# Shorter reciprocal square root on Vector, and the post-norm residual add shared between Vector and GpSimd with one ready semaphore per column half

A Trainium2 kernel in raw Bass, reviewed for correctness before it was run.

## The reference

~~~python
import jax, jax.numpy as jnp
from jax import lax
import numpy as np
D_MODEL = 1024
BATCH = 1
SEQ = 256
DEPTH = 2
HEAD_DIM = 64
ROPE_DIM = HEAD_DIM // 4
ROPE_THETA = 500000.0
NORM_EPS = 1e-6
NEG = -1e30
BAND_BLOCK = 128
MAX_POS_OFFSET = 4096
NSA_HEADS = D_MODEL // HEAD_DIM
NSA_KV_HEADS = 4
NSA_GROUP = NSA_HEADS // NSA_KV_HEADS
CMP_BLOCK = 32
CMP_STRIDE = 16
CMP_HIDDEN = 4 * HEAD_DIM
SEL_BLOCK = 64
SEL_TOPN = 8
FORCE_SCORE = 1e4
WIN = 512
NSA_Q_CHUNK = 64
NSA_IN = NSA_HEADS * HEAD_DIM + 6 * NSA_KV_HEADS * HEAD_DIM + 3 * NSA_HEADS
DIL_PATTERNS = ((128, 1), (512, 4), (2048, 16))
N_DIL = len(DIL_PATTERNS)
DIL_HEADS = D_MODEL // HEAD_DIM
DIL_IN = N_DIL * 3 * DIL_HEADS * HEAD_DIM
D_FF = ((8 * D_MODEL + 3 * 256 - 1) // (3 * 256)) * 256
N_NSA_LAYERS = (DEPTH + 1) // 2
N_DIL_LAYERS = DEPTH // 2
kernel_name = 'hybrid_nsa_dilated_swiglu_trunk'
def rmsnorm(x, g):
    xf = x.astype(jnp.float32)
    y = xf * lax.rsqrt(jnp.mean(xf * xf, axis=-1, keepdims=True) + NORM_EPS)
    return (y * g.astype(jnp.float32)).astype(x.dtype)
def rope_tables(positions):
    inv = ROPE_THETA ** (-jnp.arange(0, ROPE_DIM, 2, dtype=jnp.float32) / ROPE_DIM)
    ang = positions.astype(jnp.float32)[..., None] * inv
    return jnp.cos(ang)[:, :, None, :], jnp.sin(ang)[:, :, None, :]
def partial_rope(x, cos, sin):
    half = ROPE_DIM // 2
    x1 = x[..., :half].astype(jnp.float32)
    x2 = x[..., half:ROPE_DIM].astype(jnp.float32)
    rot = jnp.concatenate([x1 * cos - x2 * sin, x2 * cos + x1 * sin], axis=-1).astype(x.dtype)
    return jnp.concatenate([rot, x[..., ROPE_DIM:]], axis=-1)
def banded_attention(q, k, v, max_dist):
    n, L, hkv, g, dh = q.shape
    nb = -(-L // BAND_BLOCK)
    Lp = nb * BAND_BLOCK
    kw = BAND_BLOCK + max_dist
    qp = jnp.pad(q, ((0, 0), (0, Lp - L), (0, 0), (0, 0), (0, 0)))
    kp = jnp.pad(k, ((0, 0), (max_dist, Lp - L), (0, 0), (0, 0)))
    vp = jnp.pad(v, ((0, 0), (max_dist, Lp - L), (0, 0), (0, 0)))
    qb = qp.reshape(n, nb, BAND_BLOCK, hkv, g, dh).swapaxes(0, 1)
    rel = jnp.arange(BAND_BLOCK)[:, None] + max_dist - jnp.arange(kw)[None, :]
    band = (rel >= 0) & (rel <= max_dist)
    scale = dh ** -0.5
    def block(args):
        c, qc = args
        start = c * BAND_BLOCK
        kc = lax.dynamic_slice_in_dim(kp, start, kw, axis=1)
        vc = lax.dynamic_slice_in_dim(vp, start, kw, axis=1)
        kpos = start - max_dist + jnp.arange(kw)
        mask = band & (kpos >= 0)[None, :]
        s = jnp.einsum('nqhgd,nkhd->nhgqk', qc, kc).astype(jnp.float32) * scale
        s = jnp.where(mask, s, NEG)
        m = jnp.max(s, axis=-1, keepdims=True)
        p = jnp.exp(s - m)
        l = jnp.sum(p, axis=-1, keepdims=True)
        o = jnp.einsum('nhgqk,nkhd->nqhgd', (p / l).astype(vc.dtype), vc)
        lse = (m + jnp.log(l))[..., 0].transpose(0, 3, 1, 2)
        return o, lse
    o, lse = lax.map(block, (jnp.arange(nb), qb))
    o = o.swapaxes(0, 1).reshape(n, Lp, hkv, g, dh)[:, :L]
    lse = lse.swapaxes(0, 1).reshape(n, Lp, hkv, g)[:, :L]
    return o, lse
def nsa_mixer(a, cos, sin, w_in, cmp_pos, cmp_wk1, cmp_wk2, cmp_wv1, cmp_wv2, w_o):
    B, S, _ = a.shape
    H, HK, G, DH = NSA_HEADS, NSA_KV_HEADS, NSA_GROUP, HEAD_DIM
    dq, dkv = H * DH, HK * DH
    scale = DH ** -0.5
    proj = a @ w_in
    q = proj[..., :dq].reshape(B, S, H, DH)
    kv = proj[..., dq:dq + 6 * dkv].reshape(B, S, 6, HK, DH)
    k_cmp, v_cmp, k_sel, v_sel, k_win, v_win = [kv[:, :, i] for i in range(6)]
    gates = jax.nn.sigmoid(proj[..., dq + 6 * dkv:].astype(jnp.float32)).reshape(B, S, 3, HK, G)
    q_grp = q.reshape(B, S, HK, G, DH)
    q_rot = partial_rope(q, cos, sin).reshape(B, S, HK, G, DH)
    k_sel = partial_rope(k_sel, cos, sin)
    k_win = partial_rope(k_win, cos, sin)
    pos = jnp.arange(S)
    n_cmp = (S - CMP_BLOCK) // CMP_STRIDE + 1
    blk = jnp.arange(n_cmp)[:, None] * CMP_STRIDE + jnp.arange(CMP_BLOCK)[None, :]
    def compress(t, w1, w2):
        tb = t[:, blk] + cmp_pos[None, None, :, None, :]
        tb = tb.transpose(0, 1, 3, 2, 4).reshape(B, n_cmp, HK, CMP_BLOCK * DH)
        return jax.nn.silu(tb @ w1) @ w2
    kc = compress(k_cmp, cmp_wk1, cmp_wk2)
    vc = compress(v_cmp, cmp_wv1, cmp_wv2)
    c_start = jnp.arange(n_cmp) * CMP_STRIDE
    c_valid = (c_start + CMP_BLOCK - 1)[None, :] <= pos[:, None]
    s_cmp = jnp.einsum('bthgd,bchd->bhgtc', q_grp, kc).astype(jnp.float32) * scale
    p_cmp = jax.nn.softmax(jnp.where(c_valid, s_cmp, NEG), axis=-1) * c_valid
    o_cmp = jnp.einsum('bhgtc,bchd->bthgd', p_cmp.astype(vc.dtype), vc)
    n_sel = S // SEL_BLOCK
    top_n = min(SEL_TOPN, n_sel)
    j_start = jnp.arange(n_sel) * SEL_BLOCK
    overlap = ((c_start[:, None] < j_start[None, :] + SEL_BLOCK)
               & (c_start[:, None] + CMP_BLOCK > j_start[None, :])).astype(jnp.float32)
    imp = jnp.einsum('bhgtc,cj->bhtj', p_cmp, overlap)
    jb = jnp.arange(n_sel)[None, :]
    tb = (pos // SEL_BLOCK)[:, None]
    forced = (jb == 0) | (jb == tb) | (jb == tb - 1)
    score = jnp.where(forced, FORCE_SCORE, jnp.where(jb <= tb, imp, -1.0))
    _, sel_idx = lax.top_k(score, top_n)
    n_ch = S // NSA_Q_CHUNK
    n_key = top_n * SEL_BLOCK
    kb = k_sel.reshape(B, n_sel, SEL_BLOCK, HK, DH).transpose(0, 3, 1, 2, 4)
    vb = v_sel.reshape(B, n_sel, SEL_BLOCK, HK, DH).transpose(0, 3, 1, 2, 4)
    q_ch = q_rot.reshape(B, n_ch, NSA_Q_CHUNK, HK, G, DH).swapaxes(0, 1)
    i_ch = sel_idx.reshape(B, HK, n_ch, NSA_Q_CHUNK, top_n).transpose(2, 0, 1, 3, 4)
    gather = jax.vmap(jax.vmap(lambda blocks, ids: blocks[ids]))
    def sel_chunk(args):
        c, qc, ic = args
        kg = gather(kb, ic).reshape(B, HK, NSA_Q_CHUNK, n_key, DH)
        vg = gather(vb, ic).reshape(B, HK, NSA_Q_CHUNK, n_key, DH)
        kpos = (ic[..., None] * SEL_BLOCK + jnp.arange(SEL_BLOCK)).reshape(B, HK, NSA_Q_CHUNK, n_key)
        qpos = c * NSA_Q_CHUNK + jnp.arange(NSA_Q_CHUNK)
        mask = (kpos <= qpos[:, None])[:, :, None]
        s = jnp.einsum('bqhgd,bhqkd->bhgqk', qc, kg).astype(jnp.float32) * scale
        p = jax.nn.softmax(jnp.where(mask, s, NEG), axis=-1)
        return jnp.einsum('bhgqk,bhqkd->bqhgd', p.astype(vg.dtype), vg)
    o_sel = lax.map(sel_chunk, (jnp.arange(n_ch), q_ch, i_ch))
    o_sel = o_sel.swapaxes(0, 1).reshape(B, S, HK, G, DH)
    o_win, _ = banded_attention(q_rot, k_win, v_win, WIN - 1)
    branches = jnp.stack([o_cmp, o_sel, o_win], axis=2)
    o = jnp.sum(gates[..., None].astype(branches.dtype) * branches, axis=2)
    return o.reshape(B, S, H * DH) @ w_o
def to_residue(t, dil):
    B, S, H, DH = t.shape
    return t.reshape(B, S // dil, dil, H, DH).swapaxes(1, 2).reshape(B * dil, S // dil, H, DH)
def from_residue(t, B, dil):
    rest = t.shape[2:]
    L = t.shape[1]
    return t.reshape((B, dil, L) + rest).swapaxes(1, 2).reshape((B, L * dil) + rest)
def dilated_mixer(a, cos, sin, w_in, w_o):
    B, S, _ = a.shape
    H, DH = DIL_HEADS, HEAD_DIM
    proj = (a @ w_in).reshape(B, S, N_DIL, 3, H, DH)
    outs, lses = [], []
    for gi, (window, dil) in enumerate(DIL_PATTERNS):
        q = partial_rope(proj[:, :, gi, 0], cos, sin)
        k = partial_rope(proj[:, :, gi, 1], cos, sin)
        v = proj[:, :, gi, 2]
        o, lse = banded_attention(to_residue(q, dil)[:, :, :, None], to_residue(k, dil),
                                  to_residue(v, dil), window // dil)
        outs.append(from_residue(o[:, :, :, 0], B, dil))
        lses.append(from_residue(lse[:, :, :, 0], B, dil))
    alpha = jax.nn.softmax(jnp.stack(lses, axis=-1), axis=-1)
    o = jnp.einsum('bshn,bshnd->bshd', alpha.astype(a.dtype), jnp.stack(outs, axis=3))
    return o.reshape(B, S, H * DH) @ w_o
def swiglu(h, w_gu, w_down):
    gu = h @ w_gu
    g, u = gu[..., :D_FF], gu[..., D_FF:]
    return (jax.nn.silu(g) * u) @ w_down
def setup_inputs(seed: int = 0) -> dict:
    key = jax.random.key(seed)
    ks = jax.random.split(key, 20)
    f32 = jnp.float32
    def nrm(k, shape, fan_in):
        return jax.random.normal(k, shape, f32) * (fan_in ** -0.5)
    def gain(k, shape):
        return 1.0 + 0.02 * jax.random.normal(k, shape, f32)
    nA, nB = N_NSA_LAYERS, N_DIL_LAYERS
    x = jax.random.normal(ks[0], (BATCH, SEQ, D_MODEL), f32)
    positions = (jax.random.randint(ks[1], (BATCH, 1), 0, MAX_POS_OFFSET, jnp.int32)
                 + jnp.arange(SEQ, dtype=jnp.int32)[None, :])
    return {
        'x': x,
        'positions': positions,
        'norm_mix_pre': gain(ks[2], (DEPTH, D_MODEL)),
        'norm_mix_post': gain(ks[3], (DEPTH, D_MODEL)),
        'norm_ffn_pre': gain(ks[4], (DEPTH, D_MODEL)),
        'norm_ffn_post': gain(ks[5], (DEPTH, D_MODEL)),
        'ffn_w_gu': nrm(ks[6], (DEPTH, D_MODEL, 2 * D_FF), D_MODEL),
        'ffn_w_down': nrm(ks[7], (DEPTH, D_FF, D_MODEL), D_FF),
        'nsa_w_in': nrm(ks[8], (nA, D_MODEL, NSA_IN), D_MODEL),
        'nsa_cmp_pos': 0.1 * jax.random.normal(ks[9], (nA, CMP_BLOCK, HEAD_DIM), f32),
        'nsa_cmp_wk1': nrm(ks[10], (nA, CMP_BLOCK * HEAD_DIM, CMP_HIDDEN), CMP_BLOCK * HEAD_DIM),
        'nsa_cmp_wk2': nrm(ks[11], (nA, CMP_HIDDEN, HEAD_DIM), CMP_HIDDEN),
        'nsa_cmp_wv1': nrm(ks[12], (nA, CMP_BLOCK * HEAD_DIM, CMP_HIDDEN), CMP_BLOCK * HEAD_DIM),
        'nsa_cmp_wv2': nrm(ks[13], (nA, CMP_HIDDEN, HEAD_DIM), CMP_HIDDEN),
        'nsa_w_o': nrm(ks[14], (nA, NSA_HEADS * HEAD_DIM, D_MODEL), NSA_HEADS * HEAD_DIM),
        'dil_w_in': nrm(ks[15], (nB, D_MODEL, DIL_IN), D_MODEL),
        'dil_w_o': nrm(ks[16], (nB, DIL_HEADS * HEAD_DIM, D_MODEL), DIL_HEADS * HEAD_DIM),
    }
def reference(x, positions, norm_mix_pre, norm_mix_post, norm_ffn_pre, norm_ffn_post,
              ffn_w_gu, ffn_w_down, nsa_w_in, nsa_cmp_pos, nsa_cmp_wk1, nsa_cmp_wk2,
              nsa_cmp_wv1, nsa_cmp_wv2, nsa_w_o, dil_w_in, dil_w_o):
    cos, sin = rope_tables(positions)
    h = x
    for i in range(DEPTH):
        j = i // 2
        a = rmsnorm(h, norm_mix_pre[i])
        if i % 2 == 0:
            m = nsa_mixer(a, cos, sin, nsa_w_in[j], nsa_cmp_pos[j], nsa_cmp_wk1[j], nsa_cmp_wk2[j],
                          nsa_cmp_wv1[j], nsa_cmp_wv2[j], nsa_w_o[j])
        else:
            m = dilated_mixer(a, cos, sin, dil_w_in[j], dil_w_o[j])
        h = h + rmsnorm(m, norm_mix_post[i])
        f = swiglu(rmsnorm(h, norm_ffn_pre[i]), ffn_w_gu[i], ffn_w_down[i])
        h = h + rmsnorm(f, norm_ffn_post[i])
    return h
_drawn_inputs = setup_inputs
def setup_inputs(seed=0):
    import zlib
    import numpy as np
    out = dict(_drawn_inputs(seed))
    spreads = {}
    factors = {'norm_ffn_post': 3.511}
    for name, (base, spread) in spreads.items():
        noise = np.random.default_rng([zlib.crc32(name.encode()), seed]).standard_normal(out[name].shape)
        drawn = base * np.exp(spread * noise) if base else spread * noise
        out[name] = __import__('jax').numpy.asarray(drawn.astype(out[name].dtype))
    for name, factor in factors.items():
        out[name] = (out[name] * factor).astype(out[name].dtype)
    return out
~~~

## The kernel before

This version passed the check below.

Parts that the change does not touch are left out, as marked.

~~~python
from contextlib import ExitStack
import numpy as np
import concourse.bass as bass
from concourse import mybir
ALU = mybir.AluOpType
ACT = mybir.ActivationFunctionType
AX = mybir.AxisListType.X
F32 = mybir.dt.float32
F32R = mybir.dt.float32r
BF16 = mybir.dt.bfloat16
I32 = mybir.dt.int32
P = 128
D = 1024
S = 256
MT = S // P
KT = D // P
DH = 64
H = D // DH
HK = 4
G = H // HK
FF = 2816
FJ = FF // 256
EPS = 1e-6
NEG = -1e30
SCALE = DH ** -0.5
ROT = DH // 4
THETA = 500000.0
CMP, STRIDE = 32, 16
NC = (S - CMP) // STRIDE + 1
PIECE = 2048
RAW = 2
RING = 6
U_NSA = MT * H
AHEAD = 3
TWO_PI = 6.283185307179586
MAGIC = 12582912.0
INF = 3.0e38
N_CMPKV, N_SEL, N_WIN, N_WK1, N_WV1, N_Q, N_NSAO = 0, 2, 4, 6, 8, 10, 14
N_FFN0 = 18
FFN_PIECES = 3 * FJ
N_DIL = N_FFN0 + FFN_PIECES
N_DILO = N_DIL + 36
N_FFN1 = N_DILO + 4
N_END = N_FFN1 + FFN_PIECES
class Piece:
    def __init__(self, n0, it=0):
        self.n0, self.it = n0, it
    def __add__(self, k):
        return Piece(self.n0 + k, self.it)
    @property
    def slot(self):
        return self.n0 % RING
    @property
    def raw(self):
        return self.n0 % RAW
    def loaded(self):
# ... lines 57 to 71 left out
def build(nc, x, positions, norm_mix_pre, norm_mix_post, norm_ffn_pre, norm_ffn_post, ffn_w_gu,
# ... lines 73 to 75 left out
    with ctx:
        place = [(int(nc.sbuf_base) + 31) // 32 * 32]
        def sb(name, shape, dt=F32, at=None):
            size = int(np.prod(shape[1:])) * mybir.dt.size(dt)
            if at is None:
                at = place[0]
                place[0] = (at + size + 31) // 32 * 32
# ... lines 83 to 98 left out
        at_gp = zone(D * 4)
        g_post = sb("g_post", [P, D], at=at_gp)
        w2k = sb("w2k", [P, 2, 2, DH], at=at_gp)
        w2v = sb("w2v", [P, 2, DH], at=at_gp + 1024)
# ... lines 103 to 131 left out
        at_m = zone(2048)
        mask_dil = sb("mask_dil", [P, MT, 512], BF16, at=at_m)
        hid_v = sb("hid_v", [P, 2 * HK, G, 16], at=at_m)
        p_cmp = sb("p_cmp", [P, MT, H, 16], at=at_m)
        mask_nsa = sb("mask_nsa", [P, 2 * P], BF16)
        ident = sb("ident", [P, P])
        mask_c = sb("mask_c", [P, MT, 16])
        valid_c = sb("valid_c", [P, MT, 16])
        bd_mask = sb("bd_mask", [64, G])
        cos2 = sb("cos2", [P, MT, ROT])
        sin2 = sb("sin2", [P, MT, ROT])
        g_t = sb("g_t", [P, 48])
        inv_f = sb("inv_f", [P, ROT // 2])
        kc_bd = sb("kc_bd", [P, HK, 32])
        gates = sb("gates", [P, MT, 48])
        rs = sb("rs", [P, MT])
        rs_post = sb("rs_post", [P, MT])
        ssq = sb("ssq", [P, 2 * MT])
        nt = sb("nt", [P, 4])
        rs_perm = sb("rs_perm", [P, MT])
        mn = sb("mn", [P, 4, 2])
        l_u = sb("l_u", [P, 4, 2])
        rl = sb("rl", [P, 4, 2])
        mx_c = sb("mx_c", [P, MT, H])
        l_c = sb("l_c", [P, MT, H])
        pos_i = sb("pos_i", [P, MT], I32, at=at_a + 8192)
        pos_f = sb("pos_f", [P, MT], at=at_a + 8256)
        ang = sb("ang", [P, MT, 8], at=at_a + 8320)
        turns = sb("turns", [P, MT, 8], at=at_a + 8448)
        half_pi = sb("half_pi", [P, MT, 8], at=at_a + 8576)
        rope_a = sb("rope_a", [P, 8, ROT], at=at_s + 8192)
        rope_b = sb("rope_b", [P, 8, ROT], at=at_s + 8704)
        ps = ctx.enter_context(nc.psum_tensor("ps", [P, 8, 512], F32))
        def bank(b, off=0, n=512):
            return ps[:, b, off:off + n]
        def xt_bank(b, m, half):
            return {0: 4 + 2 * m + half, 2: 4 + m + 2 * half}.get(b, 6 + half)
        def xt_views(b, m, half, kt, dst):
            b_xt = xt_bank(b, m, half)
            return bank(b_xt, P * (kt % 4), P), dst[:, kt, m * P:(m + 1) * P]
        def unit_nsa(u):
            return u // 4 * 2 + u % 2, u // 2 % 2
        def ffn_order(j, m):
            return 2 * m + j if isinstance(j, int) and j < 2 else j * 2 + m
        def gu_bank(j, m):
            return 4 + (j if isinstance(j, int) and j < 2 else m)
        def score_bank(w):
            return (0, 2, 1)[w % 3]
        def tile_order(c, m, first):
            return c + 2 * m if first and c < 2 else 2 * c + m
        def proj_bank(c, m, first):
            return (6, 5)[m] if first and c == 1 else m
        def pair_units(hg, t):
            return 16 * hg + 2 * t, 16 * hg + 2 * t + 1
        def ot_bank(hg, jq):
            return 5 + jq if hg == 0 else 7 - 2 * jq
        def ot_views(hg, jq, dst):
            return (view(ps, ot_bank(hg, jq) * 512, [[S, 2], [P, 2], [1, P]]),
                    view(dst, (4 * hg + 2 * jq) * S, [[S, 2], [1, 2], [2, P]]))
        def sem(name):
            return ctx.enter_context(nc.semaphore(name))
        raw_loaded = [[sem(f"raw_loaded{i}_{k}") for k in range(2)] for i in range(RAW)]
        hi_ready, lo_ready, piece_used = sem("hi_ready"), sem("lo_ready"), sem("piece_used")
        x_loaded = [sem(f"x_loaded{m}") for m in range(MT)]
        rows_loaded, pos_loaded, w2_loaded = sem("rows_loaded"), sem("pos_loaded"), sem("w2_loaded")
        gw_loaded, out_stored = sem("gw_loaded"), sem("out_stored")
        gp_loaded = [sem(f"gp_loaded{i}") for i in range(4)]
        ident_ready, masks_ready = sem("ident_ready"), sem("masks_ready")
        dilmask_ready, rope_ready = sem("dilmask_ready"), sem("rope_ready")
        angles_ready = sem("angles_ready")
        pool_step, dve_step = sem("pool_step"), sem("dve_step")
        rows_t, gt_ready = sem("rows_t"), sem("gt_ready")
        gw_hi_ready, gw_ready = sem("gw_hi_ready"), sem("gw_ready")
        acc_done = [sem(f"acc_done{b}") for b in range(5)]
        sq_post = [sem(f"sq_post{b}") for b in range(5)]
        post_ready = [sem(f"post_ready{b}") for b in range(5)]
        h_ready = [sem(f"h_ready{b}") for b in range(5)]
        sq_h = [sem(f"sq_h{b}") for b in range(4)]
        rs_ready = [sem(f"rs_ready{b}") for b in range(4)]
        rs_turned, rs_perm_ready = sem("rs_turned"), sem("rs_perm_ready")
        xt_psum = [sem(f"xt_psum{b}") for b in range(4)]
        xt_hi_ready = [sem(f"xt_hi_ready{b}") for b in range(4)]
        xt_ready = [sem(f"xt_ready{b}") for b in range(4)]
        proj_done = [sem(f"proj_done{i}") for i in range(2)]
        proj_out = [sem(f"proj_out{i}") for i in range(2)]
        roped = [sem(f"roped{i}") for i in range(2)]
        turned = [sem(f"turned{i}") for i in range(2)]
        turn_out = [sem(f"turn_out{i}") for i in range(2)]
        rope_parts = sem("rope_parts")
        pair_act, pair_dve = sem("pair_act"), sem("pair_dve")
        tb_f_ready, tb_hi_ready, tb_ready = sem("tb_f_ready"), sem("tb_hi_ready"), sem("tb_ready")
        gate_zero, gate_sum, gate_copied = sem("gate_zero"), sem("gate_sum"), sem("gate_copied")
        gate_turned, gate_exp = sem("gate_turned"), sem("gate_exp")
        hid_sum, hid_exp, hid_ready = sem("hid_sum"), sem("hid_exp"), sem("hid_ready")
        kc_sum, kc_out, vc_out = sem("kc_sum"), sem("kc_out"), sem("vc_out")
# ... lines 227 to 246 left out
        def _(sp):
            def load(pc, *parts):
                for k, (src, c, dims) in enumerate(parts):
                    if pc.n0 >= RAW and not (pc.woven and k):
                        sp.wait_ge(lo_ready, pc.halves(2 if pc.woven else k + 1) - 2 * RAW)
                    sp.dma_start(view(w_raw, pc.raw * PIECE + c, dims), src)\
                      .then_inc(raw_loaded[pc.raw][k], 16)
            def chunk(n, w, c0, between=None):
                wv = w.rearrange("(k p) c -> p k c", p=P)
                for half in range(2):
# ... lines 257 to 260 left out
            def x_load(m):
                sp.dma_start(h[:, m, :], x[0, m * P:(m + 1) * P, :]).then_inc(x_loaded[m], 16)
            w_in = nsa_w_in[0]
            x_load(0)
            chunk(Piece(N_CMPKV), w_in, 1024, between=lambda: x_load(1))
            sp.dma_start(gw_raw[:, :, 0:48], nsa_w_in[0].rearrange("(k p) c -> p k c", p=P)[:, :, 2560:2608])\
              .then_inc(gw_loaded, 16)
            sp.dma_start(pos_i[:, :], bass.AP(positions.tensor, 0, [[1, P], [P, 2]]),
                         allow_slow_non_contiguous=True).then_inc(pos_loaded, 16)
            chunk(Piece(N_SEL), w_in, 1536)
            for dst, w in ((w2k[:, :, 0, :], nsa_cmp_wk2), (w2k[:, :, 1, :], nsa_cmp_wk2), (w2v[:, :, :], nsa_cmp_wv2)):
                sp.dma_start(dst, w[0].rearrange("(k p) d -> p k d", p=P)).then_inc(w2_loaded, 16)
            def cmp_w1(n, w):
                wv = w[0].rearrange("(k p) c -> p k c", p=P)
# ... lines 275 to 285 left out
            def ffn_loads(n0, layer):
# ... lines 287 to 297 left out
                gu_load(Piece(n0), 0)
                step(Piece(n0 + 2), 1)
                with sp.Fori(0, (FJ - 3) // 2) as it:
                    for s in range(2):
                        step(Piece(n0 + 5 + 3 * s, it), it * 2 + (2 + s))
                step(Piece(n0 + 3 * FJ - 4), FJ - 1)
                dn_load(Piece(n0 + FFN_PIECES - 1), FJ - 1)
            out_proj(N_NSAO, nsa_w_o)
            ffn_loads(N_FFN0, 0)
            for hg in range(2):
                with sp.Fori(0, 3) as pat:
                    for t in range(3):
                        chunk(Piece(N_DIL + 18 * hg + 2 * t, pat), dil_w_in[0],
                              pat * (3 * D) + (t * D + hg * 512))
            out_proj(N_DILO, dil_w_o)
            ffn_loads(N_FFN1, 1)
            for q in range(2 * MT):
                m, half = q // 2, q % 2
                sp.wait_ge(h_ready[4], q + 1)
                sp.dma_start(out[0, m * P:(m + 1) * P, half * 512:(half + 1) * 512],
                             h[:, m, half * 512:(half + 1) * 512]).then_inc(out_stored, 16)
            sp.wait_ge(out_stored, 16 * 2 * MT)
        @block.gpsimd
        def _(pool):
            done = [0]
            def link(ins):
                done[0] += 1
                ins.then_inc(pool_step, 1)
                pool.wait_ge(pool_step, done[0])
            link(pool.memset(ident[:, :], 0.0))
            pool.affine_select(out=ident[:, :], in_=ident[:, :], compare_op=ALU.not_equal, fill=1.0,
                               base=0, pattern=[[-1, P]], channel_multiplier=1).then_inc(ident_ready, 1)
            pool.memset(gw_raw[:, :, 48:P], 0.0).then_inc(gate_zero, 1)
            for i in range(ROT // 2):
                f = float(np.float32(THETA) ** np.float32(-2.0 * i / ROT))
                ins = pool.memset(inv_f[:, i:i + 1], f)
            ins.then_inc(rope_ready, 1)
            link(pool.memset(mask_nsa[:, :], 0.0))
            pool.affine_select(out=mask_nsa[:, P:2 * P], in_=mask_nsa[:, P:2 * P], compare_op=ALU.is_ge,
                               fill=-NEG, base=0, pattern=[[-1, P]], channel_multiplier=1)\
                .then_inc(masks_ready, 1)
            for t, good, bad in ((mask_c, 0.0, NEG), (valid_c, 1.0, 0.0)):
                link(pool.memset(t[:, :, :], good))
                pool.affine_select(out=t[:, :, :], in_=t[:, :, :], compare_op=ALU.is_ge, fill=bad,
                                   base=-(CMP - 1), pattern=[[P, MT], [-STRIDE, 16]],
                                   channel_multiplier=1).then_inc(masks_ready, 1)
            link(pool.memset(kc_bd[:, :, :], 0.0))
            for par in range(2):
                link(pool.memset(k_z[64 - 64 * par:128 - 64 * par, par, :, :, :], 0.0))
            link(pool.memset(bd_mask[:, :], 1.0))
            link(pool.affine_select(out=bd_mask[:, :], in_=bd_mask[:, :], compare_op=ALU.is_ge, fill=0.0,
                                    base=0, pattern=[[-16, G]], channel_multiplier=1))
            pool.affine_select(out=bd_mask[:, :], in_=bd_mask[:, :], compare_op=ALU.is_ge, fill=0.0,
                               base=15, pattern=[[16, G]], channel_multiplier=-1).then_inc(masks_ready, 1)
            def post_gain(b, w, layer):
                pool.dma_start(g_post[:, :], bass.AP(w.tensor, layer * D, [[0, P], [1, D]]))\
                    .then_inc(gp_loaded[b - 1], 16)
            pool.wait_ge(kc_sum, 1)
            post_gain(1, norm_mix_post, 0)
            pool.wait_ge(pct_psum, 2)
            link(pool.memset(mask_dil[:, :, 0:256], 0.0))
            link(pool.memset(mask_dil[:, :, 256:512], -NEG))
            for m in range(MT):
                p0 = mask_dil[:, m, 0:256].rearrange("p (b q) -> p b q", b=2)
                link(pool.affine_select(out=p0, in_=p0, compare_op=ALU.is_ge, fill=-NEG,
                                        base=m, pattern=[[-1, 2], [-2, P]], channel_multiplier=2))
                link(pool.affine_select(out=p0, in_=p0, compare_op=ALU.is_ge, fill=-NEG,
                                        base=128 - m, pattern=[[1, 2], [2, P]], channel_multiplier=-2))
            for c, step in ((256, 2), (384, 8)):
                pd = mask_dil[:, 0, c:c + P]
                for d in range(0, P, step):
                    link(pool.affine_select(out=pd, in_=pd, compare_op=ALU.not_equal, fill=0.0,
                                            base=-d, pattern=[[-1, P]], channel_multiplier=1))
            link(pool.tensor_copy(mask_dil[:, 1, 256:512], mask_dil[:, 0, 256:512]))
            pool.sem_inc(dilmask_ready, 1)
            nexts = {1: (norm_ffn_post, 0), 2: (norm_mix_post, 1), 3: (norm_ffn_post, 1)}
            for b in range(1, 5):
                for q in range(2 * MT):
                    m, c = q // 2, slice(512 * (q % 2), 512 * (q % 2) + 512)
                    pool.wait_ge(post_ready[b], q + 1)
                    pool.tensor_tensor(h[:, m, c], h[:, m, c], tmp[:, m, c], ALU.add).then_inc(h_ready[b], 1)
                if b < 4:
                    post_gain(b + 1, *nexts[b])
        @block.scalar
        def _(act):
            def split(n, halves=(0, 1)):
                if isinstance(n, int):
                    n = Piece(n)
                if n.n0 >= N_END:
                    return
                for k in halves:
                    act.wait_ge(raw_loaded[n.raw][k], n.loaded())
                    if k == 0:
                        if n.woven:
                            act.wait_ge(raw_loaded[n.raw][1], n.loaded())
                        if n.n0 >= RING or not isinstance(n.it, int):
                            act.wait_ge(piece_used, n.used() - RING)
                    c = 1024 * k
                    act.activation(w_hi[:, n.slot, c:c + 1024], w_raw[:, n.raw, c:c + 1024], ACT.Copy)\
                       .then_inc(hi_ready, 1)
            def xt_out(b, m, half, gain):
                act.wait_ge(xt_psum[b], 2 * m + half + 1)
                for k in range(4):
                    kt = 4 * half + k
                    src, dst = xt_views(b, m, half, kt, xt_hi)
                    ins = act.activation(dst, src, ACT.Copy, scale=g_t[:, 8 * gain + kt:8 * gain + kt + 1])
                ins.then_inc(xt_hi_ready[b], 1)
            def h_squares(b, m):
                act.activation(tmp[:, m, :], h[:, m, :], ACT.Square, accum_out=ssq[:, m:m + 1])\
                   .then_inc(sq_h[b], 1)
            act.dma_start(rows[0:16, :], norm_mix_pre.rearrange("l (k p) -> (l k) p", p=P))\
# ... lines 409 to 540 left out
            def exp_unit(i, w, n, parts):
# ... lines 542 to 548 left out
                ins.then_inc(expd[i], 1)
            def ot_evac(hk):
                act.wait_ge(pv_done[0], hk + 1)
                act.activation(xt_hi[:, 2 * hk:2 * hk + 2, :],
                               bank(5 + hk % 2).rearrange("p (a t) -> p a t", a=2), ACT.Copy)\
# ... lines 554 to 713 left out
            def ot_dil(hg, jq):
                act.wait_ge(pv_done[1], 2 * hg + jq + 1)
                src, dst = ot_views(hg, jq, xt_hi)
                act.activation(dst, src, ACT.Copy).then_inc(ot_hi[1], 1)
            for hg in range(2):
                if hg == 0:
# ... lines 720 to 736 left out
        def _(dve):
            done = [0]
            def link(ins):
                done[0] += 1
                ins.then_inc(dve_step, 1)
                dve.wait_ge(dve_step, done[0])
            def split(n, halves=(0, 1)):
                if isinstance(n, int):
                    n = Piece(n)
                if n.n0 >= N_END:
                    return
                for k in halves:
                    dve.wait_ge(hi_ready, n.halves(k + 1))
                    c = 1024 * k
                    dve.tensor_tensor(w_lo[:, n.slot, c:c + 1024], w_raw[:, n.raw, c:c + 1024],
                                      w_hi[:, n.slot, c:c + 1024].bitcast(F32), ALU.subtract)\
                       .then_inc(lo_ready, 1)
            def rsqrt(total, dst):
                v, hv, y, t = (nt[:, i:i + 1] for i in range(4))
                dve.tensor_scalar(hv, total, -0.5 / D, -0.5 * EPS, ALU.mult, ALU.add)
                link(dve.tensor_scalar(v, total, 1.0 / D, EPS, ALU.mult, ALU.add))
                link(dve.tensor_scalar(y.bitcast(I32), v.bitcast(I32), 1, None, ALU.logical_shift_right))
                link(dve.tensor_scalar(y.bitcast(I32), y.bitcast(I32), -1.0, float(0x5F3759DF),
                                       ALU.mult, ALU.add))
                for i in range(3):
                    link(dve.scalar_tensor_tensor(t, y, hv, y, ALU.mult, ALU.mult))
                    last = dve.scalar_tensor_tensor(y if i < 2 else dst, t, 1.5, y, ALU.add, ALU.mult)
                    if i < 2:
                        link(last)
                return last
            def h_rs(b, m):
                dve.wait_ge(sq_h[b], m + 1)
                rsqrt(ssq[:, m:m + 1], rs[:, m:m + 1]).then_inc(rs_ready[b], 1)
                dve.wait_ge(rs_ready[b], m + 1)
            def xt_lo_out(b, m, half, gain):
                dve.wait_ge(xt_hi_ready[b], 2 * m + half + 1)
                for k in range(4):
                    kt = 4 * half + k
                    src, dst = xt_views(b, m, half, kt, xt_lo)
                    _, hi = xt_views(b, m, half, kt, xt_hi)
                    ins = dve.scalar_tensor_tensor(dst, src, g_t[:, 8 * gain + kt:8 * gain + kt + 1],
                                                   hi.bitcast(F32), ALU.mult, ALU.subtract)
                ins.then_inc(xt_ready[b], 1)
            dve.wait_ge(rows_t, 1)
            dve.tensor_copy(g_t[:, :], bank(2, 0, 48)).then_inc(gt_ready, 1)
            xt_lo_out(0, 0, 0, 0)
            split(0)
            xt_lo_out(0, 0, 1, 0)
# ... lines 785 to 796 left out
            link(dve.tensor_tensor(ang[:, :, :], view(pos_f, 0, [[1, MT], [0, 8]]),
                                   view(inv_f, 0, [[0, MT], [1, 8]]), ALU.mult))
            link(dve.tensor_scalar(turns[:, :, :], ang[:, :, :], 1.0 / TWO_PI, MAGIC, ALU.mult, ALU.add))
            link(dve.tensor_scalar(turns[:, :, :], turns[:, :, :], MAGIC, None, ALU.subtract))
            c1 = 6.28125
            c2 = float(np.floor((TWO_PI - c1) * 2.0 ** 21) / 2.0 ** 21)
            for c in (c1, c2, TWO_PI - c1 - c2):
                link(dve.scalar_tensor_tensor(ang[:, :, :], turns[:, :, :], -c, ang[:, :, :],
                                              ALU.mult, ALU.add))
            link(dve.tensor_scalar(ang[:, :, :], ang[:, :, :], 3.1415925, -3.1415925, ALU.min, ALU.max))
            link(dve.scalar_tensor_tensor(half_pi[:, :, :], ang[:, :, :], -1.0, ang[:, :, :],
                                          ALU.mult, ALU.min))
            dve.tensor_scalar(half_pi[:, :, :], half_pi[:, :, :], TWO_PI / 4, None, ALU.add)\
               .then_inc(angles_ready, 1)
            def rope(i, e, stage, m, heads, table):
# ... lines 812 to 819 left out
                link(dve.tensor_tensor(rope_b[:, 0:heads, 8:16], x1,
                                       view(sin2, table * ROT + 8, [[0, heads], [1, 8]]), ALU.mult))
                dve.tensor_tensor(x16, a, b, ALU.add).then_inc(roped[i], 1)
                dve.wait_ge(roped[i], e - 2)
            split(3)
# ... lines 825 to 922 left out
            def mask_unit(i, w, n, masks):
# ... lines 924 to 926 left out
                for br, mask in enumerate(masks):
                    ins = dve.tensor_tensor_reduce(
                        out=probs[:, w % 4, br * n:(br + 1) * n], in0=bank(score_bank(w), br * n, n),
                        in1=mask, scale=1.0, scalar=INF, op0=ALU.add, op1=ALU.min,
                        accum_out=mn[:, w % 4, br:br + 1])
                ins.then_inc(masked[i], 1)
            def norm_unit(i, w, n, gate_cols):
# ... lines 934 to 936 left out
                for br, gate in enumerate(gate_cols):
                    p = probs[:, w % 4, br * n:(br + 1) * n]
                    if gate is None:
                        ins = dve.tensor_scalar(p, p, rl[:, w % 4, br:br + 1], None, ALU.mult)
                    else:
                        ins = dve.tensor_scalar(p, p, rl[:, w % 4, br:br + 1], gate, ALU.mult, ALU.mult)
                ins.then_inc(normed[i], 1)
            def norm_nsa(u):
                hd, m = unit_nsa(u)
                c = H + hd
                norm_unit(0, u, P * (m + 1), [gates[:, m, c:c + 1], gates[:, m, c + H:c + H + 1]])
            def ot_lo(hk):
                dve.wait_ge(ot_hi[0], hk + 1)
                kts = slice(2 * hk, 2 * hk + 2)
                dve.tensor_tensor(xt_lo[:, kts, :], bank(5 + hk % 2).rearrange("p (a t) -> p a t", a=2),
                                  xt_hi[:, kts, :].bitcast(F32), ALU.subtract).then_inc(ot_ready[0], 1)
            mask_unit(0, 0, P, [mask_nsa[:, P:2 * P]] * 2)
# ... lines 954 to 959 left out
            for s in range(2, U_NSA + 1):
                if s < U_NSA:
                    n = P * (unit_nsa(s)[1] + 1)
                    mask_unit(0, s, n, [mask_nsa[:, 2 * P - n:2 * P]] * 2)
                norm_nsa(s - 1)
                if s in second_half:
                    second_half[s](1)
                if s >= 15 and s % 8 == 7:
                    ot_lo((s - 15) // 8)
            split(16)
            ot_lo(HK - 1)
            def add_post(b, m):
                dve.wait_ge(sq_post[b], m + 1)
                link(rsqrt(ssq[:, MT + m:MT + m + 1], rs_post[:, m:m + 1]))
                if m == 0:
                    dve.wait_ge(gp_loaded[b - 1], 16)
                for half in range(2):
                    c = slice(512 * half, 512 * half + 512)
                    dve.scalar_tensor_tensor(tmp[:, m, c], bank(2 * m + half), rs_post[:, m:m + 1],
                                             g_post[:, c], ALU.mult, ALU.mult).then_inc(post_ready[b], 1)
            def to_ffn(b, n, gain):
                split(n + 3)
                split(n + 4)
                split(n + 5)
                add_post(b, 0)
                split(n + 6)
                split(n + 7)
                xt_lo_out(b, 0, 0, gain)
                xt_lo_out(b, 0, 1, gain)
                add_post(b, 1)
                h_rs(b, 0)
            def ffn(layer, n0):
                def hs_step(j, m):
                    dve.wait_ge(silu_done[layer], ffn_order(j, m) + 1)
                    dve.scalar_tensor_tensor(hs[:, m, :], bank(gu_bank(j, m), 256, 256), rs[:, m:m + 1],
                                             silu[:, m, :], ALU.mult, ALU.mult).then_inc(hs_ready[layer], 1)
                def ht_out(j, m):
                    dve.wait_ge(ht_hi[layer], ffn_order(j, m) + 1)
# ... lines 998 to 1082 left out
            def rope_dil(staged, products, m):
# ... lines 1084 to 1092 left out
                dve.wait_ge(rope_parts, products)
                dve.tensor_tensor(x16, rope_a[:, :, :], rope_b[:, :, :], ALU.add).then_inc(roped[1], 1)
                dve.wait_ge(roped[1], products)
            def ot_dil(hg, jq):
                dve.wait_ge(ot_hi[1], 2 * hg + jq + 1)
                src, dst = ot_views(hg, jq, xt_lo)
                _, hi = ot_views(hg, jq, xt_hi)
                dve.tensor_tensor(dst, src, hi.bitcast(F32), ALU.subtract).then_inc(ot_ready[1], 1)
            for hg in range(2):
                if hg == 0:
# ... lines 1103 to 1121 left out
        def _(pe):
# ... lines 1123 to 1137 left out
            def three(o, s_hi, s_lo, m_hi, m_lo, start, stop):
                mm(o, s_hi, m_hi, start, False)
                mm(o, s_hi, m_lo, False, False)
                return mm(o, s_lo, m_hi, False, stop)
            def gemm(b, m, pc, first, last, done=None, mid=None, need=None, by_parity=False):
                for half in range(2):
                    if half and mid:
# ... lines 1145 to 1170 left out
            for m in range(MT):
# ... lines 1172 to 1174 left out
                if m == 0:
                    pe.wait_ge(rows_loaded, 48)
                    pe.transpose(bank(2, 0, 48), rows[:, :], ident[0:48, 0:48]).then_inc(rows_t, 1)
            def nsa_gemm(e, n, mid=None):
                if e >= 2:
                    pe.wait_ge(proj_out[0], e - 1)
                m = e % 2
                need = (lambda half: pe.wait_ge(xt_ready[0], 2 * m + half + 1)) if e < 2 else None
                gemm(m, m, Piece(n), m == 0, m == 1, done=proj_done[0], need=need,
                     mid=mid)
# ... lines 1185 to 1281 left out
            U = U_NSA
# ... lines 1283 to 1313 left out
            def pv_nsa(u):
                hd, m = unit_nsa(u)
                hk, c = hd // G, hd // 2 % 2 * S + m * P
                if hk >= 2 and u % 8 == 0:
                    pe.wait_ge(ot_ready[0], hk - 1)
                pv(0, u, view(ps, (5 + hk % 2) * 512 + c, [[1, P]], p0=DH * (hd % 2), n=DH),
                   [v_nsa[:, br, kb, hk * DH:(hk + 1) * DH] for br in range(2) for kb in range(m + 1)])
                if hd % 2:
                    if u < 4:
                        pe.wait_ge(pct_out, 1)
                    elif hk == 2 and hd % G == 1:
                        pe.wait_ge(pct_out, 2)
                    g0 = hd % G // 2 * P
                    ins = pe.matmul(bank(5 + hk % 2, c, P), vc_bd[:, hk, g0:g0 + P], pc_t[:, 2 * hk + m, :],
                                    start=False, stop=True, skip_group_check=True)
                    if u % 8 == 7:
# ... lines 1330 to 1337 left out
                    turn_q(7, 1, 7, 5)
                if s == 4:
                    pe.wait_ge(turn_out[0], 8)
                if s == 6:
                    cmp_scores(1)
                if s == 15:
                    cmp_turn(1)
                if 3 <= s < U + 3:
                    turn_probs(0, s - 3, 2 * (unit_nsa(s - 3)[1] + 1))
                if s >= 5:
                    pv_nsa(s - 5)
            def out_proj(b, n, ready):
                pcs = (Piece(n), Piece(n + 2))
                gemm(0, 0, pcs[0], True, False, need=lambda half: pe.wait_ge(ready, 2 * half + 2))
                gemm(1, 0, pcs[1], True, False, done=acc_done[b])
                gemm(2, 1, pcs[0], False, True)
                def turn_m0():
                    for half in range(2):
                        pe.wait_ge(h_ready[b], half + 1)
                        xt_turn(b, 0, half, h)
                gemm(3, 1, pcs[1], False, True, done=acc_done[b], mid=turn_m0)
            def turn_h2(m, half):
                pe.wait_ge(h_ready[2], 2 * m + half + 1)
                xt_turn(2, m, half, h)
            def ffn(layer, n0):
                b = 1 + 2 * layer
                def gu(j, m, pc, mid=None, need=None):
                    gemm(gu_bank(j, m), m, pc, m == 0, m == 1, done=gu_done[layer], mid=mid, need=need)
                def ht_turn(j, m):
                    pe.wait_ge(hs_ready[layer], ffn_order(j, m) + 1)
                    for k in range(2):
                        ins = turn(6 + m, k, hs[:, m, P * k:P * k + P])
                    ins.then_inc(ht_psum[layer], 1)
                def down(j, m, pc, first=False, last=False):
                    pe.wait_ge(ht_ready[layer], ffn_order(j, m) + 1)
                    if m == 0:
                        pe.wait_ge(lo_ready, pc.halves(2))
                    for k in range(2):
                        for n in range(2):
                            c = k * D + 512 * n
                            cols = slice(k * S + m * P, k * S + (m + 1) * P)
                            ins = three(bank(2 * m + n), st_hi[:, cols], st_lo[:, cols],
                                        w_hi[:, pc.slot, c:c + 512], w_lo[:, pc.slot, c:c + 512],
                                        first and k == 0, last and k == 1)
                    if last:
                        ins.then_inc(acc_done[b + 1], 1)
                    elif m == 1:
                        ins.then_inc(piece_used, 1)
                def step(j, pc):
                    gu(j, 0, pc, mid=lambda: ht_turn(j - 1, 1))
                    down(j - 1, 0, pc + 2)
                    gu(j, 1, pc, mid=lambda: ht_turn(j, 0))
                    down(j - 1, 1, pc + 2)
                def need(m):
                    return lambda half: pe.wait_ge(xt_ready[b], 2 * m + half + 1)
                def turn_h():
                    for half in range(2):
                        pe.wait_ge(h_ready[b], 3 + half)
                        pe.wait_ge(xt_ready[b], 1 + half)
                        xt_turn(b, 1, half, h)
                gu(0, 0, Piece(n0), need=need(0))
                gu(1, 0, Piece(n0 + 2), mid=turn_h)
                pe.wait_ge(xt_ready[b], 3)
                ht_turn(0, 0)
                gu(0, 1, Piece(n0), need=need(1))
                down(0, 0, Piece(n0 + 4), first=True)
                ht_turn(1, 0)
                gu(1, 1, Piece(n0 + 2), mid=lambda: ht_turn(0, 1))
                down(0, 1, Piece(n0 + 4), first=True)
                assert owed[0] == 0
                with pe.Fori(0, (FJ - 3) // 2) as it:
                    for s in range(2):
                        step(it * 2 + (2 + s), Piece(n0 + 5 + 3 * s, it))
                j, pc, end = FJ - 1, Piece(n0 + 3 * FJ - 4), Piece(n0 + FFN_PIECES - 1)
                gu(j, 0, pc, mid=lambda: ht_turn(j - 1, 1))
                down(j - 1, 0, pc + 2)
                ht_turn(j, 0)
                down(j, 0, end, last=True)
                gu(j, 1, pc)
                down(j - 1, 1, pc + 2)
                ht_turn(j, 1)
                if layer == 0:
                    turn_h2(0, 0)
                    turn_h2(0, 1)
                down(j, 1, end, last=True)
                owed[0] = 1
            out_proj(1, N_NSAO, ot_ready[0])
# ... lines 1425 to 1515 left out
_IN = ["x", "positions", "norm_mix_pre", "norm_mix_post", "norm_ffn_pre", "norm_ffn_post", "ffn_w_gu",
       "ffn_w_down", "nsa_w_in", "nsa_cmp_pos", "nsa_cmp_wk1", "nsa_cmp_wk2", "nsa_cmp_wv1",
       "nsa_cmp_wv2", "nsa_w_o", "dil_w_in", "dil_w_o"]
def kernel(**inputs):
# ... lines 1520 to 1523 left out
    for name in _IN:
        a = np.ascontiguousarray(inputs[name])
        arrays[f"in_{name}"] = a
        args.append(nc.dram_tensor(f"in_{name}", a.shape, mybir.dt.from_np(a.dtype),
                                   kind="ExternalInput").ap())
    out = nc.dram_tensor("out_h", (1, S, D), F32, kind="ExternalOutput").ap()
# ... lines 1530 to 1533 left out
~~~

## The change

The change shortens the serial tail after each mixer and FFN. `rsqrt` becomes a magic-constant seed from one multiply-add on the bits, one tuned Newton step and one third-order correction, which needs fewer dependent Vector operations than three Newton steps. The residual add is divided: GpSimd adds columns 0 to 511 while Vector adds columns 512 to 1023 itself. `h_ready` becomes one semaphore per half, so the transposes and the final stores wait only for the half they read.

~~~diff
--- before.py
+++ after.py
@@ -34,8 +34,9 @@
 AHEAD = 3
 TWO_PI = 6.283185307179586
 MAGIC = 12582912.0
 INF = 3.0e38
+RS_MAGIC, RS_A, RS_K = float(0x5F210000), 1.207094421068867, 1.3861413103946667
 N_CMPKV, N_SEL, N_WIN, N_WK1, N_WV1, N_Q, N_NSAO = 0, 2, 4, 6, 8, 10, 14
 N_FFN0 = 18
 FFN_PIECES = 3 * FJ
 N_DIL = N_FFN0 + FFN_PIECES
@@ -146,9 +147,9 @@
         gates = sb("gates", [P, MT, 48])
         rs = sb("rs", [P, MT])
         rs_post = sb("rs_post", [P, MT])
         ssq = sb("ssq", [P, 2 * MT])
-        nt = sb("nt", [P, 4])
+        nt = sb("nt", [P, 6])
         rs_perm = sb("rs_perm", [P, MT])
         mn = sb("mn", [P, 4, 2])
         l_u = sb("l_u", [P, 4, 2])
         rl = sb("rl", [P, 4, 2])
@@ -204,9 +205,9 @@
         gw_hi_ready, gw_ready = sem("gw_hi_ready"), sem("gw_ready")
         acc_done = [sem(f"acc_done{b}") for b in range(5)]
         sq_post = [sem(f"sq_post{b}") for b in range(5)]
         post_ready = [sem(f"post_ready{b}") for b in range(5)]
-        h_ready = [sem(f"h_ready{b}") for b in range(5)]
+        h_ready = [[sem(f"h_ready{b}_{half}") for half in range(2)] for b in range(5)]
         sq_h = [sem(f"sq_h{b}") for b in range(4)]
         rs_ready = [sem(f"rs_ready{b}") for b in range(4)]
         rs_turned, rs_perm_ready = sem("rs_turned"), sem("rs_perm_ready")
         xt_psum = [sem(f"xt_psum{b}") for b in range(4)]
@@ -312,9 +313,9 @@
             out_proj(N_DILO, dil_w_o)
             ffn_loads(N_FFN1, 1)
             for q in range(2 * MT):
                 m, half = q // 2, q % 2
-                sp.wait_ge(h_ready[4], q + 1)
+                sp.wait_ge(h_ready[4][half], m + 1)
                 sp.dma_start(out[0, m * P:(m + 1) * P, half * 512:(half + 1) * 512],
                              h[:, m, half * 512:(half + 1) * 512]).then_inc(out_stored, 16)
             sp.wait_ge(out_stored, 16 * 2 * MT)
         @block.gpsimd
@@ -371,12 +372,12 @@
             link(pool.tensor_copy(mask_dil[:, 1, 256:512], mask_dil[:, 0, 256:512]))
             pool.sem_inc(dilmask_ready, 1)
             nexts = {1: (norm_ffn_post, 0), 2: (norm_mix_post, 1), 3: (norm_ffn_post, 1)}
             for b in range(1, 5):
-                for q in range(2 * MT):
-                    m, c = q // 2, slice(512 * (q % 2), 512 * (q % 2) + 512)
-                    pool.wait_ge(post_ready[b], q + 1)
-                    pool.tensor_tensor(h[:, m, c], h[:, m, c], tmp[:, m, c], ALU.add).then_inc(h_ready[b], 1)
+                for m in range(MT):
+                    pool.wait_ge(post_ready[b], m + 1)
+                    pool.tensor_tensor(h[:, m, 0:512], h[:, m, 0:512], tmp[:, m, 0:512], ALU.add)\
+                        .then_inc(h_ready[b][0], 1)
                 if b < 4:
                     post_gain(b + 1, *nexts[b])
         @block.scalar
         def _(act):
@@ -751,20 +752,19 @@
                     dve.tensor_tensor(w_lo[:, n.slot, c:c + 1024], w_raw[:, n.raw, c:c + 1024],
                                       w_hi[:, n.slot, c:c + 1024].bitcast(F32), ALU.subtract)\
                        .then_inc(lo_ready, 1)
             def rsqrt(total, dst):
-                v, hv, y, t = (nt[:, i:i + 1] for i in range(4))
+                v, hv, hk, y, t, y15 = (nt[:, i:i + 1] for i in range(6))
+                link(dve.tensor_scalar(v, total, 1.0 / D, EPS, ALU.mult, ALU.add))
                 dve.tensor_scalar(hv, total, -0.5 / D, -0.5 * EPS, ALU.mult, ALU.add)
-                link(dve.tensor_scalar(v, total, 1.0 / D, EPS, ALU.mult, ALU.add))
-                link(dve.tensor_scalar(y.bitcast(I32), v.bitcast(I32), 1, None, ALU.logical_shift_right))
-                link(dve.tensor_scalar(y.bitcast(I32), y.bitcast(I32), -1.0, float(0x5F3759DF),
-                                       ALU.mult, ALU.add))
-                for i in range(3):
-                    link(dve.scalar_tensor_tensor(t, y, hv, y, ALU.mult, ALU.mult))
-                    last = dve.scalar_tensor_tensor(y if i < 2 else dst, t, 1.5, y, ALU.add, ALU.mult)
-                    if i < 2:
-                        link(last)
-                return last
+                link(dve.tensor_scalar(y.bitcast(I32), v.bitcast(I32), -0.5, RS_MAGIC, ALU.mult, ALU.add))
+                link(dve.scalar_tensor_tensor(t, y, hv, y, ALU.mult, ALU.mult))
+                link(dve.scalar_tensor_tensor(y, t, RS_A, y, ALU.add, ALU.mult))
+                dve.tensor_scalar(hk, hv, RS_K * RS_K, None, ALU.mult)
+                dve.tensor_scalar(y15, y, 1.5 * RS_K, None, ALU.mult)
+                link(dve.scalar_tensor_tensor(t, y, hk, y, ALU.mult, ALU.mult))
+                link(dve.scalar_tensor_tensor(t, t, 5.0 / 3.0, t, ALU.add, ALU.mult))
+                return dve.scalar_tensor_tensor(dst, t, 1.25, y15, ALU.add, ALU.mult)
             def h_rs(b, m):
                 dve.wait_ge(sq_h[b], m + 1)
                 rsqrt(ssq[:, m:m + 1], rs[:, m:m + 1]).then_inc(rs_ready[b], 1)
                 dve.wait_ge(rs_ready[b], m + 1)
@@ -974,10 +974,15 @@
                 if m == 0:
                     dve.wait_ge(gp_loaded[b - 1], 16)
                 for half in range(2):
                     c = slice(512 * half, 512 * half + 512)
-                    dve.scalar_tensor_tensor(tmp[:, m, c], bank(2 * m + half), rs_post[:, m:m + 1],
-                                             g_post[:, c], ALU.mult, ALU.mult).then_inc(post_ready[b], 1)
+                    ins = dve.scalar_tensor_tensor(tmp[:, m, c], bank(2 * m + half), rs_post[:, m:m + 1],
+                                                   g_post[:, c], ALU.mult, ALU.mult)
+                    if half == 0:
+                        ins.then_inc(post_ready[b], 1)
+                link(ins)
+                dve.tensor_tensor(h[:, m, 512:D], h[:, m, 512:D], tmp[:, m, 512:D], ALU.add)\
+                   .then_inc(h_ready[b][1], 1)
             def to_ffn(b, n, gain):
                 split(n + 3)
                 split(n + 4)
                 split(n + 5)
@@ -1352,13 +1357,13 @@
                 gemm(1, 0, pcs[1], True, False, done=acc_done[b])
                 gemm(2, 1, pcs[0], False, True)
                 def turn_m0():
                     for half in range(2):
-                        pe.wait_ge(h_ready[b], half + 1)
+                        pe.wait_ge(h_ready[b][half], 1)
                         xt_turn(b, 0, half, h)
                 gemm(3, 1, pcs[1], False, True, done=acc_done[b], mid=turn_m0)
             def turn_h2(m, half):
-                pe.wait_ge(h_ready[2], 2 * m + half + 1)
+                pe.wait_ge(h_ready[2][half], m + 1)
                 xt_turn(2, m, half, h)
             def ffn(layer, n0):
                 b = 1 + 2 * layer
                 def gu(j, m, pc, mid=None, need=None):
@@ -1391,9 +1396,9 @@
                 def need(m):
                     return lambda half: pe.wait_ge(xt_ready[b], 2 * m + half + 1)
                 def turn_h():
                     for half in range(2):
-                        pe.wait_ge(h_ready[b], 3 + half)
+                        pe.wait_ge(h_ready[b][half], 2)
                         pe.wait_ge(xt_ready[b], 1 + half)
                         xt_turn(b, 1, half, h)
                 gu(0, 0, Piece(n0), need=need(0))
                 gu(1, 0, Piece(n0 + 2), mid=turn_h)
~~~

## The check

The check is the build for the chip, then a run in the instruction-level simulator with its race detector on. The run must end, and the outputs must be finite and agree with the reference within bounds. The ways it can end:

A. it passes
B. a data race: two accesses to the same memory (SBUF, PSUM or DRAM) that nothing orders, a PSUM bank conflict among them
C. a semaphore race: a wait that different increments can meet, or an increment or clear that is not ordered with a wait and can change what the wait sees
D. deadlock or hang: instructions wait on each other for ever, whether the build finds the cycle, the simulator stops, or the run times out
E. NaN or inf turns up in an output or on the way
F. wrong values: finite, but they differ from the reference by more than the check allows
G. a read of memory that was never written or still holds another tile's data, or an access out of bounds
H. the build refuses the kernel: no space, an operand or instruction that the hardware rules do not allow, or a check of the builder such as low-precision accumulation
I. the chip stops the program with an error

## The review, before the run

**Numerics of `rsqrt`.** With s = v·(K·y)², `t` is −s/2. The last three lines give K·y·(15/8 − 5s/4 + 3s²/8), the correct third-order step.
- Seed for v = 1: bits 0x3F610000 = 0.8789. The first step gives 0.7215, times K = 1.00004.
- v = 1.5 and v = 2 end within about 7e-4 after that step. The cubic correction takes this to about 1e-9.
- fp32 rounding of the bit arithmetic costs only units of 64 in the seed. Safe.
- `nt` grows from 16 to 24 bytes, within the same 32-byte slot.

**Semaphore counts.** `post_ready[b]` now gets one increment per `m`, and Pool waits for `m + 1`. `h_ready[b][0]` is raised only by Pool and `h_ready[b][1]` only by Vector, two each. The waits in `turn_m0` (1), `turn_h` (2), `turn_h2` (`m + 1`) and the SP stores (`m + 1`) all match. Five more semaphores should fit.

**`h` and `tmp`, upper half.** Vector's add follows `link(ins)`, so its read of `tmp` is ordered. Earlier readers of `h` should be ordered through PE, ACT and `sq_post`. Later readers follow `h_ready[b][1]`. The squares on ACT should follow `xt_psum`, but their call sites are not shown.

**PSUM banks `2 * m + half`.** `h_ready[b][1]` is raised after both Vector reads, so PE's later reuse stays ordered.

**`g_post` (first doubtful place).** Vector reads it in both halves of `add_post`, and Pool reloads it with `post_gain(b + 1, *nexts[b])`.
- Before, Pool waited for `post_ready[b]` to reach 4, so all four Vector reads were finished before the DMA was issued.
- Now only `if half == 0: ins.then_inc(post_ready[b], 1)` signals. Pool's last wait is for 2, raised by `m = 1, half = 0`.
- The next Vector instruction, `m = 1, half = 1`, still reads `g_post[:, 512:1024]`. Its completion goes to `dve_step`, and the add after it goes to `h_ready[b][1]`. Pool waits on neither.
- Pool does one 512-column add and issues the DMA over all of `g_post`. That add usually outlasts the Vector read, but time is not an ordering.
- This write-after-read is unordered for b = 1, 2 and 3. A Pool wait on `h_ready[b][1] >= 2` before `post_gain` would close it.

**`hk` in `rsqrt` (second doubtful place).** `dve.tensor_scalar(hk, hv, ...)` and `dve.tensor_scalar(y15, y, ...)` are both issued without `link`. The next line, `link(dve.scalar_tensor_tensor(t, y, hk, y, ...))`, reads `hk` as its scalar.
- The last wait before that read belongs to the instruction that wrote `y`, which precedes the write of `hk`.
- The Trainium skill page "VectorE: DVE Perf Modes" says program order does not make a same-engine read-after-write safe. It reports that one intervening operation hid the effect in measurement, and `y15` is such an operation. There is still no semaphore edge.
- `hv` is safe, because the linked write of `y` follows it. `y15` is safe, because two linked operations follow it. A `link` on `y15` would cover `hk`.
- If the detector counts same-engine hazards, this fires first, at `h_rs(0, 0)`.

**Deadlock.** Vector's new add waits only on its own `dve_step`, and Pool waits for less than before. No new cycle is visible.

The least trusted place is the `g_post` reload against Vector's last half. It crosses engines and no chain of waits covers it. The unlinked `hk` comes second.

A 5%, B 89%, C 1%, D 1%, E 1%, F 1%, G 1%, H 1%, I 0%

Forecast: B

## The result

The version failed with a data race.

~~~text
RaceCondition: Single-core race (core 0)
READ(nt_105) without proper synchronization with prior op WRITE(nt_105) which is DVE instruction #27, but this READ is only synchronized with DVE instructions through #26.
Prior Instruction I-2377 : DVE TensorScalarPtr wait:S[dve_step]>=4 out=[dt.float32@nt_105_set+2:[[6, 128], [1, 1]]] in=[dt.float32@nt_105_set+1:[[6, 128], [1, 1]], 1.9213877323826438] op0=AluOpType.mult reverse0=False op1=AluOpType.bypass reverse1=False apply_transpose=False is_tensor_scalar_addr=False is_scalar_tensor_tensor=False is_tensor_tensor_scan=False negate_second_output=False 
Current Instruction I-2379 : DVE TensorScalarPtr out=[dt.float32@nt_105_set+4:[[6, 128], [1, 1]]] in=[dt.float32@nt_105_set+3:[[6, 128], [1, 1]], dt.float32@nt_105_set+2:[[6, 128], [1, 1]], dt.float32@nt_105_set+3:[[6, 128], [1, 1]]] op0=AluOpType.mult reverse0=False op1=AluOpType.mult reverse1=False apply_transpose=False is_tensor_scalar_addr=False is_scalar_tensor_tensor=True is_tensor_tensor_scan=False negate_second_output=False  update:S[dve_step]++1
~~~

## The repair

A later version passed the same check. Against the failing version:

~~~diff
--- before.py
+++ after.py
@@ -372,18 +372,19 @@
             link(pool.tensor_copy(mask_dil[:, 1, 256:512], mask_dil[:, 0, 256:512]))
             pool.sem_inc(dilmask_ready, 1)
             nexts = {1: (norm_ffn_post, 0), 2: (norm_mix_post, 1), 3: (norm_ffn_post, 1)}
             for b in range(1, 5):
                 for m in range(MT):
                     pool.wait_ge(post_ready[b], m + 1)
                     pool.tensor_tensor(h[:, m, 0:512], h[:, m, 0:512], tmp[:, m, 0:512], ALU.add)\
                         .then_inc(h_ready[b][0], 1)
                 if b < 4:
+                    pool.wait_ge(h_ready[b][1], MT)
                     post_gain(b + 1, *nexts[b])
         @block.scalar
         def _(act):
             def split(n, halves=(0, 1)):
                 if isinstance(n, int):
                     n = Piece(n)
                 if n.n0 >= N_END:
                     return
                 for k in halves:
@@ -752,20 +753,20 @@
                     dve.tensor_tensor(w_lo[:, n.slot, c:c + 1024], w_raw[:, n.raw, c:c + 1024],
                                       w_hi[:, n.slot, c:c + 1024].bitcast(F32), ALU.subtract)\
                        .then_inc(lo_ready, 1)
             def rsqrt(total, dst):
                 v, hv, hk, y, t, y15 = (nt[:, i:i + 1] for i in range(6))
                 link(dve.tensor_scalar(v, total, 1.0 / D, EPS, ALU.mult, ALU.add))
                 dve.tensor_scalar(hv, total, -0.5 / D, -0.5 * EPS, ALU.mult, ALU.add)
                 link(dve.tensor_scalar(y.bitcast(I32), v.bitcast(I32), -0.5, RS_MAGIC, ALU.mult, ALU.add))
                 link(dve.scalar_tensor_tensor(t, y, hv, y, ALU.mult, ALU.mult))
+                dve.tensor_scalar(hk, hv, RS_K * RS_K, None, ALU.mult)
                 link(dve.scalar_tensor_tensor(y, t, RS_A, y, ALU.add, ALU.mult))
-                dve.tensor_scalar(hk, hv, RS_K * RS_K, None, ALU.mult)
                 dve.tensor_scalar(y15, y, 1.5 * RS_K, None, ALU.mult)
                 link(dve.scalar_tensor_tensor(t, y, hk, y, ALU.mult, ALU.mult))
                 link(dve.scalar_tensor_tensor(t, t, 5.0 / 3.0, t, ALU.add, ALU.mult))
                 return dve.scalar_tensor_tensor(dst, t, 1.25, y15, ALU.add, ALU.mult)
             def h_rs(b, m):
                 dve.wait_ge(sq_h[b], m + 1)
                 rsqrt(ssq[:, m:m + 1], rs[:, m:m + 1]).then_inc(rs_ready[b], 1)
                 dve.wait_ge(rs_ready[b], m + 1)
             def xt_lo_out(b, m, half, gain):
~~~

## Which parts matter

Each of these was run through the same check:

- only the part of the repair at lines 381 to 381 (from `post_gain(b + 1, *nexts[b])`) of the failing version: failed with a data race, as before
- only the part of the repair at lines 761 to 762 (from `link(dve.scalar_tensor_tensor(y, t, RS_A, y, ALU.add, ALU.mult))`) of the failing version: failed with a data race ("RaceCondition: Single-core race (core 0) / WRITE(g_post_58) without proper synchronization with prior op READ(g_post_58) which is DVE instruction #427, but this WRITE is only synchronized with DVE instructions through #426. The current op is SDMA packets on SWDGE queue 0 (qPoolDynamic) engines 0,1,2,3,4,5,6,7,8,9,10,11,12,13,14,15 (#1 on engine 0). / Prior Instruction I-2984 : DVE TensorScalarPtr out=[dt.float32@tmp_53_set+1536:[[2048, 128], [1, 512]]] in=[dt.float32@ps_set+1536:[[4096, 128], [1, 512]], dt.float32@rs_post_103_set+1:[[2, 128], [1, 1]], dt")

## Why

The change left two orderings out. The first one stopped the run.

**The reported race is on `hk`.** After the linked Newton step, the failing version issues `dve.tensor_scalar(hk, hv, RS_K * RS_K, None, ALU.mult)` and the `y15` line, both without `link`. The next line, `link(dve.scalar_tensor_tensor(t, y, hk, y, ALU.mult, ALU.mult))`, reads `hk`.

The message matches these lines exactly. `nt_105_set+2` is column 2 of `nt`, which is `hk`. The constant 1.9213877323826438 is `RS_K * RS_K`. The reader writes column 4, `t`, from column 3, `y`, and column 2.

`link` puts a wait on its own instruction's increment before whatever follows. Up to the `hk` line, `rsqrt` has four links: `v`, the seed of `y`, `t`, and the step of `y`. The printed `wait:S[dve_step]>=4` therefore fits the first `rsqrt` call. That wait covers Vector instructions through the write of `y`, #26. The write of `hk` is #27, and no wait stands between it and its reader. `y15` in between carries no wait either.

**The second race is on `g_post`.** The change keeps `post_ready[b]` only on half 0, so Pool's last wait of 2 is met by the read for `m = 1`, half 0. Vector's next instruction still reads `g_post[:, 512:1024]`, while Pool goes on to `post_gain(b + 1, *nexts[b])`, which overwrites all of `g_post`.

The run with only the `rsqrt` part of the repair shows this. The prior read, #427, writes `tmp_53_set+1536` from `ps_set+1536`. That is 1024 + 512 in `tmp` and bank 3 in PSUM, so `m = 1`, half 1. The DMA is synchronized only through #426.

**The repair.**
- The `hk` line moves above `link(dve.scalar_tensor_tensor(y, t, RS_A, y, ALU.add, ALU.mult))`. That link's wait now covers `hk` as well. `hv` is already covered by the linked seed. The number of operations and links is the same as before.
- `pool.wait_ge(h_ready[b][1], MT)` holds the reload until both of Vector's upper-half adds are done. Each add follows `link(ins)`, and `ins` is the half-1 read of `g_post`. So the wait reaches exactly the read that was uncovered.

Both are real ordering edges and not a way round the checker. Both are needed: the Pool wait alone failed as before, and the `rsqrt` part alone failed on `g_post`.

The new constants, the wider `nt`, the split `h_ready` waits on PE and SP, and Vector's own residual add stand unchanged in the passing version. They were not the cause.

The printed `g_post` report does not name its `b`. The call site of the first `rsqrt` is in lines left out. A `link` on `y15` in place of the move would also put a wait between `hk` and its reader; not run.

## On a chip

The `hk` race would probably do no harm on a chip: the Trainium skill page "VectorE: DVE Perf Modes" reports that one intervening Vector operation removed the stale read in its measurement, and `y15` stands between, though no completion wait guarantees it. The `g_post` race is a real cross-engine hazard by the code: if the reload landed before Vector's last read, half a row of gains would come from the next norm. Pool's 512-column add and the DMA's latency make that unlikely; no run shown was on a chip.

## The review in hindsight

The forecast of B was right, and the review named both races with the correct lines. For `g_post`, the deciding step was seeing that only half 0 still signals while half 1 still reads. The run with one part repaired reported that very pair. For `hk`, it found that the last wait before the read belongs to the instruction ahead of the write, which is the tool's #26 against #27.

The flaw is the order of trust. The review put `hk` second and made it depend on "If the detector counts same-engine hazards", though it rightly said that in that case this fires first. The kernel itself gave strong evidence on that point. Its `link` helper makes Vector wait on its own increment, and the old `rsqrt` had a link between each write and the reads that depend on it, in a version that passed. That discipline would be needless if same-engine order sufficed. It made `hk` the likelier first report, since `rsqrt` runs before any `g_post` reload.

The suggested `link` on `y15` was not the repair used, and it was not run. The suggested Pool wait on `h_ready[b][1]` is the part of the repair that covers `g_post`.

## What to carry to other kernels

When a dependent chain is rewritten on one engine, take each operand of each instruction and find the wait that lies between its write and this read; an unrelated instruction in between is not a wait. For a compute write that has no waited-for increment of its own, check that a later compute instruction on the same engine has one and that this wait stands before the reader, or, for a reader on the same engine, that an explicit drain stands between the two; here, moving the helper value ahead of a link that was already there supplied that wait without another operation or link. When a change removes a semaphore increment, list every buffer that increment protected, including those the waiter overwrites afterwards. One reported race can hide another: here each part of the repair alone still failed.
